# A change to a kernel

A Trainium2 kernel in Tile. Each change is traced through the code before it is run; then its result is given, and at the end why.

## The inputs

From the reference program:

~~~python
D_MODEL = 2048
BATCH = 1
SEQ = 256
DEPTH = 1
EPS = 1e-6
GLA_HEADS = 8
GLA_DV = D_MODEL // 2 // GLA_HEADS
GLA_DK = GLA_DV // 2
GLA_GATE_RANK = 16
GLA_GATE_NORMALIZER = 16.0
GLA_CHUNK = 64
MOBA_HEADS = 8
MOBA_HEAD_DIM = D_MODEL // 2 // MOBA_HEADS
MOBA_BLOCK = 256
MOBA_TOPK = 3
MOBA_QCHUNK = 32
ROPE_THETA = 500000.0
ROPE_DIMS = MOBA_HEAD_DIM // 4
PEER_HEADS = 8
PEER_N_KEYS = 128
PEER_N_EXPERTS = PEER_N_KEYS * PEER_N_KEYS
PEER_QUERY_DIM = 256
PEER_TOPK = 16
PEER_TOKEN_CHUNK = 128
IN_SPLITS = (GLA_HEADS * GLA_DK, GLA_HEADS * GLA_DK, GLA_HEADS * GLA_DV, GLA_HEADS * GLA_DV, GLA_GATE_RANK,
             MOBA_HEADS * MOBA_HEAD_DIM, MOBA_HEADS * MOBA_HEAD_DIM, MOBA_HEADS * MOBA_HEAD_DIM)
IN_WIDTH = sum(IN_SPLITS)
MIX_WIDTH = GLA_HEADS * GLA_DV + MOBA_HEADS * MOBA_HEAD_DIM
kernel_name = "hybrid_gla_moba_peer_adaln"
_drawn_inputs = setup_inputs
def setup_inputs(seed: int = 0) -> dict:
    key = jax.random.key(seed)
    ks = jax.random.split(key, 16)
    D = D_MODEL
    nrm = lambda k, shape, s: jax.random.normal(k, shape, jnp.float32) * s
    return {
        "x": nrm(ks[0], (BATCH, SEQ, D), 1.0),
        "c": nrm(ks[1], (BATCH, D), 1.0),
        "positions": jnp.broadcast_to(jnp.arange(SEQ, dtype=jnp.int32)[None, :], (BATCH, SEQ)),
        "w_ada": nrm(ks[2], (D, 6 * D), 0.5 * D ** -0.5),
        "b_ada": nrm(ks[3], (6 * D,), 0.01),
        "norm1_g": 1.0 + nrm(ks[4], (D,), 0.02),
        "w_in": nrm(ks[5], (D, IN_WIDTH), D ** -0.5),
        "gla_w_a2": nrm(ks[6], (GLA_GATE_RANK, GLA_HEADS * GLA_DK), GLA_GATE_RANK ** -0.5),
        "gla_b_a": nrm(ks[7], (GLA_HEADS * GLA_DK,), 0.1),
        "gla_norm_g": 1.0 + nrm(ks[8], (GLA_DV,), 0.02),
        "moba_q_norm_g": 1.0 + nrm(ks[9], (MOBA_HEAD_DIM,), 0.02),
        "moba_k_norm_g": 1.0 + nrm(ks[10], (MOBA_HEAD_DIM,), 0.02),
        "w_out": nrm(ks[11], (MIX_WIDTH, D), MIX_WIDTH ** -0.5),
        "norm2_g": 1.0 + nrm(ks[12], (D,), 0.02),
        "peer_w_q": nrm(ks[13], (D, PEER_HEADS * PEER_QUERY_DIM), D ** -0.5),
        "peer_sub_keys": nrm(ks[14], (PEER_HEADS, 2, PEER_N_KEYS, PEER_QUERY_DIM // 2), (PEER_QUERY_DIM // 2) ** -0.5),
        "peer_u": nrm(jax.random.fold_in(ks[15], 0), (PEER_N_EXPERTS, D), D ** -0.5),
        "peer_v": nrm(jax.random.fold_in(ks[15], 1), (PEER_N_EXPERTS, D), 1.0),
    }
def setup_inputs(seed=0):
    import zlib
    import numpy as np
    out = dict(_drawn_inputs(seed))
    spreads = {}
    factors = {'norm1_g': 3.979,
     'gla_b_a': 3.576,
     'gla_norm_g': 16.518,
     'moba_q_norm_g': 23.573,
     'moba_k_norm_g': 8.0,
     'norm2_g': 8.0}
    for name, (base, spread) in spreads.items():
        noise = np.random.default_rng([zlib.crc32(name.encode()), seed]).standard_normal(out[name].shape)
        drawn = base * np.exp(spread * noise) if base else spread * noise
        out[name] = __import__('jax').numpy.asarray(drawn.astype(out[name].dtype))
    for name, factor in factors.items():
        out[name] = (out[name] * factor).astype(out[name].dtype)
    return out
~~~

## The kernel

This version passes the check below. Parts that the changes do not touch are left out, as marked.

~~~python
import math
from contextlib import ExitStack
import numpy as np
import concourse.bass as bass
import concourse.tile as tile
from concourse import mybir
from concourse._compat import with_exitstack
F32 = mybir.dt.float32
F32R = mybir.dt.float32r
F16 = mybir.dt.float16
I32 = mybir.dt.int32
U32 = mybir.dt.uint32
AF = mybir.ActivationFunctionType
OP = mybir.AluOpType
AX = mybir.AxisListType
PSUM = bass.MemoryType.PSUM
D = 2048
T = 256
KB = D // 128
EPS = 1e-6
NJ = 128
LOPOOL = True
ADA_AT = (15, 18, 21, 24, 27, 30, 48, 51, 54, 57, 60, 80, 83, 86, 89, 92)
AHEAD = 16
EARLY = 4
ATLAST = 1
ROOM = 8
IDLE = 1
START = 2
SPLITS = 3
LOADS = 7
EARLYX = 4
WFIRST = 5
WMORE = 2
ON_V = (121,)
ANGLES = 12
SMALL = 2
FIRSTS = (8, 21, 42, 55)
ROPES = (65, 66, 69, 73)
ATTENDS = (76, 79, 79, 83, 85, 86)
GLA = 90
SILU = 98
GATE = 104
RESID = 111
LEAD = -30
SLOPE = 20
MORE = 42
GATE_SCALE = 4096.0
NEG = -3.0e38
MASKED = -1.0e30
def _pieces(value, bits, n):
    out, rest = [], value
    for _ in range(n - 1):
        e = math.floor(math.log2(abs(rest)))
        step = 2.0 ** (e - bits + 1)
        p = math.trunc(rest / step) * step
        out.append(p)
        rest -= p
    out.append(float(np.float32(rest)))
    return out
@with_exitstack
def hybrid_layer(ctx, tc, x, c, c_row, pos, w_ada, w_gate, b_cols, n1g, w_in, w_ga, wa2, ba, gla_g, q_g, k_g,
                 w_out, n2g, w_q, keys, u, v, out, dbg=None):
    nc = tc.nc
    V, S, G, P = nc.vector, nc.scalar, nc.gpsimd, nc.tensor
    consts = ctx.enter_context(tc.tile_pool(name="consts", bufs=1))
    hTp = ctx.enter_context(tc.tile_pool(name="hTp", bufs=4))
    dram = ctx.enter_context(tc.tile_pool(name="dram", bufs=1, space=bass.MemoryType.DRAM))
    ctx.enter_context(tc.manual_schedule(engines={mybir.EngineType.SP}))
    def dump(name, ap):
        if dbg and name in dbg:
            nc.sync.dma_start(out=dbg[name], in_=ap)
    def const(shape, dtype, name):
        return consts.tile(shape, dtype, name=name)
    ccol = const([128, KB], F32, "ccol")
    jp = const([128, 128], F32, "jp")
    G.iota(jp, pattern=[[1, 128]], base=0, channel_multiplier=-1, allow_small_or_imprecise_dtypes=True)
    ident = const([128, 128], F32, "ident")
    V.tensor_scalar(ident, jp, 0.0, None, op0=OP.is_equal)
    ones = const([128, 128], F32, "ones")
    V.memset(ones, 1.0)
    io128 = const([128, 128], F16, "io128")
    G.iota(io128, pattern=[[1, 128]], base=0, channel_multiplier=0, allow_small_or_imprecise_dtypes=True)
    io16 = const([128, 16], F32, "io16")
    G.iota(io16, pattern=[[1, 16]], base=0, channel_multiplier=0, allow_small_or_imprecise_dtypes=True)
    nhalf = const([128, 16], F32, "nhalf")
    V.memset(nhalf, -0.5)
# ... lines 88 to 92 left out
    def load(src, pool, width=2048):
        raw = pool.tile([128, width], F32, name="raw")
        if len(src.shape) == 3:
            nc.sync.dma_start(out=raw.rearrange("p (b n) -> p b n", b=src.shape[1]), in_=src)
        else:
            nc.sync.dma_start(out=raw, in_=src)
        return raw
    def rstd_of(pool, ss, n, width, tag):
        r = pool.tile([128, n], F32, name=tag, tag=tag)
        G.tensor_scalar(r, ss, 1.0 / width, EPS, op0=OP.mult, op1=OP.add)
        G.tensor_tensor(r, r, nhalf[:, :n], op=OP.pow)
        return r
    clock = {"PE": 0.0}
    def pe(out, lhs, rhs, **kw):
        clock["PE"] += rhs.free_size() / 1000 * (0.422 if rhs.dtype == F32R else 0.836)
        P.matmul(out, lhs, rhs, **kw)
    def mm3(ps, lh, ll, rh, rl, start, stop):
        pe(ps, lh, rh, start=start, stop=False)
        pe(ps, lh, rl, start=False, stop=False)
        pe(ps, ll, rh, start=False, stop=stop)
    sc = const([128, KB], F32, "sc")
    def ada_step(ch, b, acc, raw):
        for k in range(2):
            kb = 2 * b + k
            w = raw[:, 512 * k:512 * (k + 1)]
            if kb == 0:
                V.tensor_scalar(acc, w, sc[:, 0:1], None, op0=OP.mult)
            else:
                V.scalar_tensor_tensor(acc, w, sc[:, kb:kb + 1], acc, op0=OP.mult, op1=OP.add)
    def ada_end(ch, acc, ps):
        with tc.high_priority():
            for k in range(4):
                pe(ps[:, k:k + 1], acc[:, 128 * k:128 * (k + 1)], ones[:, 0:1], start=True, stop=True)
            V.tensor_tensor(mod[:, 4 * ch:4 * ch + 4], ps[:, 0:4], bcol[:, 4 * ch:4 * ch + 4], op=OP.add)
    def split_hi(r, pool=None, tag="hl"):
        t = (pool or hlp).tile([128, 2, 1024], F32R, name="hl", tag=tag)
        S.activation(t[:, 0], r, AF.Copy)
        return t
    def split_lo(r, t, eng):
        eng.tensor_tensor(t[:, 1], r, t[:, 0].bitcast(F32), op=OP.subtract)
        return t
    def split(r, eng):
        return split_lo(r, split_hi(r), eng)
    def shifted(k0, n, zT, which):
        full = w4([128, n, T], "full")
        for k in range(n):
            V.tensor_scalar(full[:, k], zT[:, k], acol[:, which, k0 + k:k0 + k + 1],
                            mod[:, 48 * which + k0 + k:48 * which + k0 + k + 1], op0=OP.mult, op1=OP.add)
        return full
    def hi_of(full, t=None, k0=0, n=4):
        if t is None:
            t = hTp.tile([128, 2, 4, T], F32R, name="hT")
        S.activation(t[:, 0, k0:k0 + n], full, AF.Copy)
        return t
    def lo_of(full, t, k0=0, n=4):
        V.tensor_tensor(t[:, 1, k0:k0 + n], full, t[:, 0, k0:k0 + n].bitcast(F32), op=OP.subtract)
        return t
    def a_cols(which, k0, n=4):
        V.scalar_tensor_tensor(acol[:, which, k0:k0 + n], mod[:, 48 * which + 16 + k0:48 * which + 16 + k0 + n],
                               1.0, ncol[:, which, k0:k0 + n], op0=OP.add, op1=OP.mult)
    front = ExitStack()
    pj = ctx.enter_context(tc.tile_pool(name="pj", bufs=1))
    rawp = ctx.enter_context(tc.tile_pool(name="rawp", bufs=6))
    hlp = ctx.enter_context(tc.tile_pool(name="hl1", bufs=4))
    adap = front.enter_context(tc.tile_pool(name="adap", bufs=3))
    c1 = front.enter_context(tc.tile_pool(name="c1", bufs=1))
    wk = front.enter_context(tc.tile_pool(name="wk", bufs=2))
    psA = front.enter_context(tc.tile_pool(name="psA", bufs=2, space=PSUM))
    def w4(shape, name, dtype=F32):
        return wk.tile(shape, dtype, name=name, tag="w4", bufs=3)
    def w2(shape, name, dtype=F32):
        return wk.tile(shape, dtype, name=name, tag="w2", bufs=3)
    def mm_ps(name="mm"):
        return psA.tile([128, 512], F32, name=name, tag="mm", bufs=4)
    def tp_ps(name="tp"):
        return psA.tile([128, 512], F32, name=name, tag="tp", bufs=2)
    def at_ps(name="at"):
        return psA.tile([128, 512], F32, name=name, tag="at", bufs=2)
    def big(name, slot):
        return pj.tile([128, 2048], F32, name=name, tag=f"pj{slot}")
    EN = mybir.EngineType
    ordered = ExitStack()
    ordered.enter_context(tc.manual_schedule(engines={EN.PE, EN.DVE, EN.Activation, EN.Pool}))
    def pair_of(name):
        t = hTp.tile([128, 2, 2048], F32, name=name, tag="x2", bufs=1)
        return [t[:, 0], t[:, 1]]
    scb = c1.tile([128, 2048], F32, name="scb")
    modp = c1.tile([128, 2, 80], F32, name="modp")
    crow = big("crow", 5)[0:1]
    nc.sync.dma_start(out=crow, in_=c_row)
    chunks = [0, 4, 1, 5, 2, 6, 3, 7, 8, 9, 10, 11, 12, 16, 13, 17, 14, 18, 15, 19]
    groups = [(0, 2), (16, 2), (2, 2), (18, 2)] + [(4 * ch, 4) for ch in chunks[2:]]
    columns = [(m + i, hf) for m, n in groups for i in range(n) for hf in range(2)]
    ends = {(m + n - 1, 1): slice(m, m + n) for m, n in groups}
    coming, ada = [], {"loaded": 0, "done": 0}
    def ada_load():
        if ada["loaded"] < len(columns):
            m, hf = columns[ada["loaded"]]
            coming.append((load(w_ada[m, hf], adap, 1024), m, hf))
            ada["loaded"] += 1
    def ada_op():
        if not coming:
            return
        raw, m, hf = coming.pop(0)
        V.scalar_tensor_tensor(raw, raw, 1.0, scb[:, 1024 * hf:1024 * (hf + 1)], op0=OP.mult, op1=OP.mult,
                               accum_out=modp[:, hf, m:m + 1])
        ada["done"] += 1
        ms = ends.get((m, hf))
        if ms:
            V.tensor_tensor(mod[:, ms], modp[:, 0, ms], modp[:, 1, ms], op=OP.add)
            V.tensor_tensor(mod[:, ms], mod[:, ms], bcol[:, ms], op=OP.add)
        ada_load()
    def ada_until(n):
        while ada["done"] < n:
            ada_op()
    sums = [(n, [(0, hf)]) for hf in range(2) for n in range(12)] + [(n, [(1, 0), (1, 1)]) for n in range(12)]
    sums += [(n, [(q, 0), (q, 1)]) for q in (2, 3) for n in range(6)] + [(n, [(2, 0), (2, 1), (3, 0), (3, 1)]) for n in range(6, 12)]
    items = [("in", q, n, hf, group) for n, group in sums for q, hf in group]
    items += [("out", 0, n, i) for n in range(4) for i in range(4)]
    items += [None] * IDLE
    items += [("out", 1, n, i) for n in range(4) for i in range(4)]
    weights_in = [it for it in items if it]
    raws, parts = [], []
    def w_load():
        if len(raws) < len(weights_in):
            kind, q, n, i = weights_in[len(raws)][:4]
            raws.append(load(w_in[n, q, i] if kind == "in" else w_out[q, n, i // 2, i % 2], rawp, 1024))
    def w_split(eng=G):
        if len(parts) < len(weights_in):
            parts.append(split(raws[len(parts)], eng))
    xs = pair_of("x")
    nc.sync.dma_start(out=xs[0], in_=x[0:128])
    ada_load()
# ... lines 226 to 228 left out
    for n in range(4):
        ps = mm_ps("cb")
        P.matmul(ps, ones[0:1], crow[:, 512 * n:512 * (n + 1)], start=True, stop=True)
        S.activation(scb[:, 512 * n:512 * (n + 1)], ps, AF.Silu)
    nc.sync.dma_start(out=bcol, in_=b_cols)
    nc.sync.dma_start(out=ncol[:, 0], in_=n1g)
    cmask = c1.tile([128, 128], F32, name="cmask")
    V.tensor_scalar(cmask, jp, 0.0, MASKED, op0=OP.is_gt, op1=OP.mult)
    low = c1.tile([128, 128], F32, name="low")
    V.tensor_scalar(low, jp, 0.0, 0.0625, op0=OP.is_ge, op1=OP.mult)
    V.memset(low[0:64, 64:128], 0.0)
    upp = c1.tile([128, 128], F32, name="upp")
    V.tensor_scalar(upp, jp, 0.0, 0.0625, op0=OP.is_lt, op1=OP.mult)
    V.memset(upp[64:128, 0:64], 0.0)
    allow = c1.tile([128, 128], U32, name="allow")
    V.tensor_scalar(allow, low, 0.0, None, op0=OP.is_gt)
    chunk_of = c1.tile([128, 2], F32, name="chunk_of")
# ... lines 246 to 248 left out
    ss = [wk.tile([128, 2], F32, name="ssh") for _ in range(2)]
    for i in range(START):
        ada_op()
    for tt in range(2):
        for hf in range(2):
            S.activation(w4([128, 1024], "sq"), xs[tt][:, 1024 * hf:1024 * (hf + 1)], AF.Square, accum_out=ss[tt][:, hf:hf + 1])
    rs = []
    for tt in range(2):
        V.tensor_tensor(ss[tt][:, 0:1], ss[tt][:, 0:1], ss[tt][:, 1:2], op=OP.add)
        for _ in range(2 - 2 * tt):
# ... lines 259 to 262 left out
    zTt = [hTp.tile([128, 2048], F32, name=name, tag="hT") for name in ("zTa", "zTb")]
    def turn_x(p2s):
        for p2 in p2s:
            ps = tp_ps()
            for k in range(2):
                for tt in range(2):
                    kb = 2 * p2 + k
                    P.transpose(ps[:, 256 * k + 128 * tt:256 * k + 128 * (tt + 1)], xs[tt][:, 128 * kb:128 * (kb + 1)], ident)
            S.activation(zTt[p2 // 4][:, 512 * (p2 % 4):512 * (p2 % 4 + 1)], ps, AF.Copy)
            yield
    for _ in turn_x(range(EARLYX)):
# ... lines 274 to 278 left out
    h1 = [None] * 4
    def first_h(q, k0=0, n=4):
        ada_until(16 * q + 4 * (k0 + n))
        a_cols(0, 4 * q + k0, n)
        zT4 = zTt[q // 2][:, 1024 * (q % 2):1024 * (q % 2 + 1)].rearrange("p (k t) -> p k t", k=4)
        full = shifted(4 * q + k0, n, zT4[:, k0:k0 + n], 0)
        yield
        h1[q] = hi_of(full, h1[q], k0, n)
        yield
        lo_of(full, h1[q], k0, n)
    def run(gen):
        for _ in gen:
            pass
    for _ in range(WMORE):
# ... lines 293 to 296 left out
    wa2t = c1.tile([32, 512], F32, name="wa2t")
    glag = c1.tile([128, 128], F32, name="glag")
    qkg = c1.tile([128, 2, 32], F32, name="qkg")
    qkcol = c1.tile([128, 2], F32, name="qkcol")
# ... lines 301 to 305 left out
    gahl = c1.tile([128, 2, KB * 16], F32R, name="gahl")
    ga = c1.tile([128, 2, 16], F32, name="ga")
    def small_loads():
        D_ = nc.sync
# ... lines 310 to 329 left out
    cs = c1.tile([128, 2, 2, 16], F32, name="cs")
    tabs = c1.tile([128, 2, 2, 4, 16], F32, name="tabs")
    freq = c1.tile([128, 16], F32, name="freq")
# ... lines 333 to 335 left out
    posf = c1.tile([128, 2], F32, name="posf")
    ang = c1.tile([128, 2, 2, 16], F32, name="ang")
    kk = c1.tile([128, 2, 2, 16], F32, name="kk")
    magic = 1.5 * 2.0 ** 23
    def reduce_by(a, k, period, bits, n):
        V.tensor_scalar(k, a, 1.0 / period, magic, op0=OP.mult, op1=OP.add)
        V.tensor_scalar(k, k, magic, None, op0=OP.subtract)
        for p in _pieces(period, bits, n):
            V.scalar_tensor_tensor(a, k, -p, a, op0=OP.mult, op1=OP.add)
# ... lines 345 to 364 left out
    held = {}
    def project(q, n, hf, group, part):
        first, last = (q, hf) == group[0], (q, hf) == group[-1]
        if first:
# ... lines 369 to 402 left out
    mixm = [hTp.tile([128, 2, 4, T], F32R, name="mixm", tag="hT") for _ in range(2)]
    scale = 128.0 ** -0.5
    def rope(tt, i):
# ... lines 406 to 410 left out
        ss8 = wk.tile([128, 8], F32, name="ss8")
# ... lines 412 to 434 left out
    def attend(tt, h0):
        nk, nh = tt + 1, 4 // (tt + 1)
# ... lines 437 to 447 left out
        mx = wk.tile([128, nh], F32, name="mx")
        V.tensor_reduce(mx, sm, AX.X, OP.max, negate=True)
        yield
        den = wk.tile([128, nh], F32, name="den")
# ... lines 452 to 475 left out
    gaT = c1.tile([32, T], F32, name="gaT")
    V.memset(gaT, 1.0)
    mixg = []
    def gate_silu():
        for tt in range(2):
            g2 = gg[:, 1024 * tt:1024 * (tt + 1)]
            S.activation(g2, g2, AF.Silu)
        yield
        for tt in range(2):
            g3 = gg[:, 1024 * tt:1024 * (tt + 1)].rearrange("p (h d) -> p h d", h=8)
            V.tensor_tensor(g3, g3, glag[:, None, :].to_broadcast([128, 8, 128]), op=OP.mult)
            yield
    def gla():
# ... lines 489 to 544 left out
        decs = wk.tile([128, 2, 8], F32, name="dec")
# ... lines 546 to 552 left out
        before = [states[0][:, 0], states[0][:, 1], states[1][:, 0], states[1][:, 1]]
        V.memset(before[0], 0.0)
        pas = []
        def scores(tt, par):
            pa = at_ps("pa")
            qdT, kdT = gTT[:, 1024 * tt:1024 * tt + 512], gTT[:, 1024 * tt + 512:1024 * (tt + 1)]
            rows = slice(64 * par, 64 * par + 64)
            for h in range(4):
                cols = slice(128 * h, 128 * (h + 1))
                pe(pa[:, cols], kdT[rows, cols], qdT[rows, cols], start=True, stop=True)
            return pa
        def masked(tt, par, pa):
            am = quarter(tt, par)
            V.memset(am, 0.0)
            V.copy_predicated(am.rearrange("p (h l) -> p h l", h=4), allow[:, None, :].to_broadcast([128, 4, 128]),
                              pa.rearrange("p (h l) -> p h l", h=4))
        def update(cc):
            tt, trow = cc // 2, slice(64 * (cc % 2), 64 * (cc % 2 + 1))
            pup = tp_ps("pup")
            for hh in range(8):
                rows = slice(64 * (hh % 2), 64 * (hh % 2) + 64)
                pe(pup[rows, 128 * (hh // 2):128 * (hh // 2 + 1)], quarter(tt, 3)[trow, 64 * hh:64 * (hh + 1)],
                         gv[trow, 1024 * tt + 128 * hh:1024 * tt + 128 * (hh + 1)], start=True, stop=True)
            return pup
        def updated(cc, pup):
            for hp in range(4):
                hs, dc = slice(128 * hp, 128 * (hp + 1)), 2 * hp + cc % 2
                V.scalar_tensor_tensor(before[cc + 1][:, hs], before[cc][:, hs], decs[:, cc // 2, dc:dc + 1], pup[:, hs],
                                       op0=OP.mult, op1=OP.add)
        def read(tt):
            qdT = gTT[:, 1024 * tt:1024 * tt + 512]
            po_ = [at_ps("po0"), at_ps("po1")]
            for hh in range(8):
                par, slot = hh % 2, hh // 2
                rows, ocol = slice(64 * par, 64 * par + 64), slice(128 * slot, 128 * (slot + 1))
                for cc in range(2):
                    pe(po_[par][64 * cc:64 * (cc + 1), ocol], qdT[rows, 128 * slot + 64 * cc:128 * slot + 64 * (cc + 1)],
                             before[2 * tt + cc][rows, ocol], start=True, stop=False)
                pe(po_[par][:, ocol], quarter(tt, par)[:, 128 * slot:128 * (slot + 1)],
                         gv[:, 1024 * tt + 128 * hh:1024 * tt + 128 * (hh + 1)], start=False, stop=True)
            return po_
        def taken(tt, po_):
            oo = w4([128, 8, 128], "oo")
            sq = ges[tt][:, 0:1024].rearrange("p (h d) -> p h d", h=8)
            for par in range(2):
                o3 = po_[par].rearrange("p (h d) -> p h d", h=4)
                S.activation(oo.rearrange("p (h b) d -> p b h d", b=2)[:, par], o3, AF.Copy)
                S.activation(sq.rearrange("p (h b) d -> p b h d", b=2)[:, par], o3, AF.Square)
            return oo, sq
        def normed(tt, oo, sq):
            ss8 = wk.tile([128, 8], F32, name="ss8")
# ... lines 604 to 633 left out
        mixg.extend(hTp.tile([128, 2, 4, T], F32R, name="mixg", tag="hT") for _ in range(2))
        t0 = taken(0, po0)
# ... lines 636 to 638 left out
        masked(1, 1, pas[1])
        n0 = normed(0, *t0)
        next(n0)
        yield
        po1 = read(1)
        next(n0)
        yield
        t1 = taken(1, po1)
        next(n0)
        yield
        n1 = normed(1, *t1)
        next(n1)
        run(n0)
        yield
        next(n1)
        yield
        next(n1)
        yield
        run(n1)
    ssx = c1.tile([128, 2, 4], F32, name="ssx")
    x2 = pair_of("x2")
    gate1 = []
    def gate_one():
        ada_until(96)
        gate1.append(big("gate1", 3))
        for q in range(4):
            dg = w2([128, 512], "dg")
            for k in range(4):
                V.tensor_scalar(dg[:, 128 * k:128 * (k + 1)], ident, mod[:, 32 + 4 * q + k:33 + 4 * q + k], None, op0=OP.mult)
            yield
            ps = tp_ps("g1")
            pe(ps, ones, dg, start=True, stop=True)
            S.activation(gate1[0][:, 512 * q:512 * (q + 1)], ps, AF.Copy)
    def out_project(half, n, i, part):
# ... lines 673 to 685 left out
        def after():
            for tt in range(2):
                t = x2[tt][:, ns]
                if half == 0:
                    S.activation(t, pss[tt], AF.Copy)
                else:
                    g = w2([128, 512], "gated")
                    V.tensor_tensor(g, pss[tt], gate1[0][:, ns], op=OP.mult)
                    V.tensor_tensor(t, t, g, op=OP.add)
                    S.activation(g, t, AF.Square, accum_out=ssx[:, tt, n:n + 1])
            if half == 1:
                active.append(turned(n))
        return after
    def residual():
        for n in range(4):
            ns = slice(512 * n, 512 * (n + 1))
            xr = [w2([128, 512], "xr") for _ in range(2)]
            for tt in range(2):
                S.dma_start(out=xr[tt], in_=x[128 * tt:128 * (tt + 1), ns])
            yield
            for tt in range(2):
                t = x2[tt][:, ns]
                V.tensor_tensor(t, t, gate1[0][:, ns], op=OP.mult)
                V.tensor_tensor(t, t, xr[tt], op=OP.add)
    z2 = []
    def turned(n):
        if n % 2 == 0:
            z2.append(big("z2", n).rearrange("p (k t) -> p k t", k=8))
        yield
        yield
        for k2 in range(2):
            ps = tp_ps()
            for k in range(2):
                for tt in range(2):
                    kb = 4 * n + 2 * k2 + k
                    P.transpose(ps[:, 256 * k + 128 * tt:256 * k + 128 * (tt + 1)], x2[tt][:, 128 * kb:128 * (kb + 1)], ident)
            k0 = 4 * (n % 2) + 2 * k2
            S.activation(z2[n // 2][:, k0:k0 + 2], ps.rearrange("p (k t) -> p k t", k=2), AF.Copy)
    begins = [(SMALL, small_loads()), (ANGLES, angle_steps()), (1, turn_x(range(EARLYX, 8))), (GLA, gla()), (SILU, gate_silu()), (GATE, gate_one()),
              (RESID, residual())]
# ... lines 726 to 728 left out
    active, after, at = [], None, 0
    while len(parts) < SPLITS:
        w_split()
    for step, it in enumerate(items):
        if it:
            while len(raws) < min(len(weights_in), at + LOADS):
                w_load()
            w_split(V if step in ON_V else G)
            nxt = (project if it[0] == "in" else out_project)(*it[1:], parts[at])
            at += 1
        else:
            nxt = None
        while coming and 1.456 * (len(raws) + ada["loaded"]) + LEAD < clock["PE"] + (SLOPE * step + MORE * max(0, step - 58)) / 100:
            ada_op()
        if after:
            after()
        after = nxt
        active += [g for at_, g in begins if at_ == step]
        active = [g for g in active if next(g, g) is not g]
    if after:
        after()
    for g in active:
        run(g)
    if dbg:
        for i, m in enumerate(mixg + mixm):
            dump(f"mix{i}", m.bitcast(F32))
    ktile = big("keys", 4)
    S.dma_start(out=ktile, in_=keys)
    selt = big("sel", 5)
    rs = []
    for tt in range(2):
        ss1 = wk.tile([128, 1], F32, name="ss")
        V.tensor_reduce(ss1, ssx[:, tt], AX.X, OP.add)
        rs.append(rstd_of(wk, ss1, 1, D, "rs"))
    ada_op()
# ... lines 764 to 766 left out
    rows = at_ps("rows")
    pe(rows[:, 0:T], ones, dg, start=True, stop=True)
    h2 = []
    for q in range(4):
# ... lines 771 to 773 left out
        t = hTp.tile([128, 2, 4, T], F32R, name="hT")
# ... lines 775 to 786 left out
    if dbg:
        for tt in range(2):
            dump(f"x2_{tt}", x2[tt])
        for q in range(4):
            dump(f"h2_{q}", h2[q].bitcast(F32))
# ... lines 792 to 795 left out
    def q_head(h, mid=None):
        qt = adap.tile([128, 2, T], F32, name="qt", tag="raw")
        order = [(cc, hf) for hf in range(2) for cc in range(2)] if h == 0 else [(cc, hf) for cc in range(2) for hf in range(2)]
        parts, pq = {}, {}
        for cc, hf in order:
            if h == 0 or hf == 0:
                for f in ((hf,) if h == 0 else range(2)):
                    parts[cc, f] = split(load(w_q[2 * h + cc, f], rawp, 1024), (G, V)[cc * f])
            if hf == 0:
                pq[cc] = mm_ps("pq")
        runs = [(cc, 4 * i) for i in range(4) for cc in range(2)] if h == 0 else [(cc, 4 * i) for cc in range(2) for i in range(4)]
        for cc, k0 in runs:
            for kb in range(k0, k0 + 4):
                pt_ = parts[cc, kb // 8]
                cs_ = slice(128 * (kb % 8), 128 * (kb % 8 + 1))
                hq = h2[kb // 4]
                mm3(pq[cc][:, 0:T], pt_[:, 0, cs_], pt_[:, 1, cs_], hq[:, 0, kb % 4], hq[:, 1, kb % 4], kb == 0, kb == KB - 1)
            if mid and (cc, k0) == (0, 4):
                mid()
            if k0 == 12:
                S.activation(qt[:, cc], pq[cc][:, 0:T], AF.Copy)
        return qt
    def top_k(h, qt, pair):
        ipos, indf = pair
        for tt in range(2):
            ps = at_ps("sps")
            for cc in range(2):
                P.matmul(ps[:, 128 * cc:128 * (cc + 1)], qt[:, cc, 128 * tt:128 * (tt + 1)],
                         ktile[:, 128 * (2 * h + cc):128 * (2 * h + cc + 1)], start=True, stop=True)
            tk = w4([128, 3, 256], "tk")
            sv = tk[:, 0].rearrange("p (c k) -> p c k", c=2)
# ... lines 827 to 831 left out
            val = wk.tile([128, 2, 16], F32, name="val")
            ind = wk.tile([128, 2, 16], U32, name="ind")
# ... lines 834 to 850 left out
    def pick(h, pair):
# ... lines 852 to 857 left out
        V.tensor_copy(ab[:, 0:2], rc)
        row, col, t0, t1 = (ab[:, i] for i in range(4))
        V.scalar_tensor_tensor(t0, row, 9.0, col, op0=OP.is_ge, op1=OP.mult)
        V.tensor_scalar(t1, row, 1.0, 8.0, op0=OP.is_equal, op1=OP.mult)
        V.tensor_tensor(row, row, t0, op=OP.add)
        V.tensor_tensor(col, col, t0, op=OP.subtract)
        V.tensor_scalar(row, row, 1.0, 0.0, op0=OP.subtract, op1=OP.max)
        V.tensor_tensor(col, col, t1, op=OP.add)
        eqs = []
        for tt in range(2):
            for cc in range(2):
                eq = w2([128, 2, 16, 16], "eq")
                V.tensor_tensor(eq, ab[:, cc, 32 * tt:32 * (tt + 1)].rearrange("p (h k) -> p h k", h=2)[:, :, :, None].to_broadcast([128, 2, 16, 16]),
                                io16[:, None, None, :].to_broadcast([128, 2, 16, 16]), op=OP.is_equal)
                G.tensor_tensor(eq, eq, indf[:, tt, cc, :, None, :].to_broadcast([128, 2, 16, 16]), op=OP.mult)
                eqs.append((eq, sel[:, tt, cc, 16 * h:16 * (h + 2)].rearrange("p (h k) -> p h k", h=2)))
        return eqs
    def picked(eqs):
        for eq, o in eqs:
            V.tensor_reduce(o, eq, AX.X, OP.add)
    gels = [big(f"gel{i}", i).rearrange("p (j t) -> p j t", j=8) for i in range(2)]
    def gel_of(j):
        return gels[j % AHEAD // 8][:, j % 8]
    def u_half(j, hf):
        return split(load(u[j, :, 1024 * hf:1024 * (hf + 1)], rawp, 1024), G)
    def u_steps(j, place, parts=None):
        pa = place("pa")
        for kb in range(KB):
            if kb % 8 == 0:
                part = parts[kb // 8] if parts else u_half(j, kb // 8)
            cs_ = slice(128 * (kb % 8), 128 * (kb % 8 + 1))
            hq = h2[kb // 4]
            mm3(pa[:, 0:T], part[:, 0, cs_], part[:, 1, cs_], hq[:, 0, kb % 4], hq[:, 1, kb % 4], kb == 0, kb == KB - 1)
            if kb == KB - 1:
                S.activation(gel_of(j), pa[:, 0:T], AF.Gelu)
            if kb % 2:
                yield
    def u_block(j, place, parts=None):
        for _ in u_steps(j, place, parts):
            pass
    kept = dram.tile([2, 128, 2048], F32, name="kept")
    ctx.enter_context(tc.manual_schedule(engines={mybir.EngineType.PE}))
    qts, pair, eqs = {0: q_head(0)}, None, []
    def rank(h):
        nonlocal pair, eqs
        if h % 2 == 0:
            b0 = 1280 + 192 * (h // 2 % 2)
            pair = (selt[:, b0:b0 + 64].bitcast(U32).rearrange("p (t h k) -> p t h k", t=2, h=2),
                    selt[:, b0 + 64:b0 + 192].rearrange("p (t c h k) -> p t c h k", t=2, c=2, h=2))
        top_k(h, qts.pop(h), pair)
        picked(eqs)
        eqs = pick(h - 1, pair) if h % 2 else []
    for h in range(8):
        early = h < min(ROOM, 7)
        if h < 7:
            qts[h + 1] = q_head(h + 1, (lambda: rank(h)) if early else None)
        else:
            for j in range(ATLAST):
                u_block(j, mm_ps)
        if h == 1:
            for tt in range(2):
                nc.sync.dma_start(out=kept[tt], in_=x2[tt])
        if not early:
            rank(h)
    picked(eqs)
    for j in range(ATLAST, EARLY):
        u_block(j, mm_ps)
    for tt in range(2):
        ex = wk.tile([128, 8, 16], F32, name="ex")
        V.tensor_tensor(ex, tv[tt], tv[tt][:, :, 0:1].to_broadcast([128, 8, 16]), op=OP.subtract)
        S.activation(ex, ex, AF.Exp)
        den = wk.tile([128, 8], F32, name="ss8")
        V.tensor_reduce(den, ex, AX.X, OP.add)
        V.reciprocal(den, den)
        V.tensor_tensor(sel[:, tt, 2].rearrange("p (h k) -> p h k", h=8), ex,
# ... lines 933 to 935 left out
            P.transpose(ps[:, 128 * i:128 * (i + 1)], sel[:, tt, i], ident)
        ts = slice(128 * tt, 128 * (tt + 1))
        V.tensor_copy(idx[:, :, ts], ps[:, 0:256].rearrange("p (c t) -> p c t", c=2))
        V.tensor_scalar(ghl[:, ts, 0], ps[:, 256:384], GATE_SCALE, None, op0=OP.mult)
        V.scalar_tensor_tensor(ghl[:, ts, 1], ps[:, 256:384], GATE_SCALE, ghl[:, ts, 0], op0=OP.mult, op1=OP.subtract)
        if dbg:
            dump(f"sel{tt}", sel[:, tt])
    front.close()
    gp = ctx.enter_context(tc.tile_pool(name="gp", bufs=1, reuse_waits="tile"))
    dk = ctx.enter_context(tc.tile_pool(name="dk", bufs=2, reuse_waits="tile"))
    psU = ctx.enter_context(tc.tile_pool(name="psU", bufs=1, space=PSUM, reuse_waits="tile"))
    own = [(0, 0), (1, 0), (1, 1), (2, 0), (3, 0), (3, 1)]
    banks = ["out%d%d" % o for o in own[:2]] + ["A", "rot"] + ["out%d%d" % o for o in own[2:]]
    def bank(tag, name=None, shape=(128, 512)):
        return psU.tile(list(shape), F32, name=name or tag, tag=tag)
    units = {}
    def unit(n):
        if n not in units:
            if n % 3 < 2:
                units[n] = gp.tile([128, 16, T], F32, name="G", tag=f"G{n % 3}")
            else:
                units[n] = hTp.tile([128, 16, T], F32, name="G", tag="x2", bufs=1)
        return units[n]
    def g_hot(j0, nj, t0):
        nt = 256 // nj
        eqj = dk.tile([128, nt, nj], F16, name="eqj")
        V.tensor_tensor(eqj, io128[:, None, j0:j0 + nj].to_broadcast([128, nt, nj]),
                        idx[:, 1, t0:t0 + nt, None].to_broadcast([128, nt, nj]), op=OP.is_equal)
        p2 = dk.tile([128, nt, 2, nj], F16, name="p2")
        V.tensor_tensor(p2, eqj[:, :, None, :].to_broadcast([128, nt, 2, nj]),
                        ghl[:, t0:t0 + nt, :, None].to_broadcast([128, nt, 2, nj]), op=OP.mult)
        p1 = []
        for t8 in range(nt // 8):
            p1.append(dk.tile([128, 8, 128], F16, name="p1"))
            V.tensor_tensor(p1[-1], io128[:, None, :].to_broadcast([128, 8, 128]),
                            idx[:, 0, t0 + 8 * t8:t0 + 8 * (t8 + 1), None].to_broadcast([128, 8, 128]), op=OP.is_equal)
        return j0, nj, t0, p1, p2
    def g_mm(hot, tag):
        j0, nj, t0, p1, p2 = hot
        pg = bank(tag, "pg", (128, 256 // nj, 2, nj))
        for t in range(256 // nj):
            P.matmul(pg[:, t].rearrange("p s j -> p (s j)"), p1[t // 8][:, t % 8], p2[:, t].rearrange("p s j -> p (s j)"),
                     start=True, stop=True)
        return j0, nj, t0, pg
    def g_sum(j0, nj, t0, pg):
        for n in range(nj // 16):
            V.tensor_reduce(unit(j0 // 16 + n)[:, :, t0:t0 + 256 // nj],
                            pg[:, :, :, 16 * n:16 * (n + 1)].rearrange("p t s j -> p j t s"), AX.X, OP.add)
    for t in banks:
        bank(t)
    unit(0)
    def rest():
        for j in range(EARLY, AHEAD - 1):
            yield from u_steps(j, lambda name: bank(("A", "out30")[j % 2], name))
    steps, total, done = rest(), 8 * (AHEAD - 1 - EARLY), 0
    for ch in range(16):
        g_sum(*g_mm(g_hot(0, 16, 16 * ch), ("rot", "out31")[ch % 2]))
        while done < total * (ch + 1) // 16:
            next(steps)
            done += 1
    pout, acc = {}, {}
    for o in own:
        pout[o] = bank("out%d%d" % o)
    order = [(0, 1), (0, 0), (1, 0), (2, 1), (1, 1), (2, 0), (3, 0), (3, 1)]
    accs = big("accs", 5)
    for o in order:
        if o not in pout:
            acc[o] = accs[:, 512 * len(acc):512 * (len(acc) + 1)]
    parts, wts, pending = {}, {}, None
    def v_hi(j, hf):
        raw = load(v[j, :, 1024 * hf:1024 * (hf + 1)], rawp, 1024)
        parts[j, hf] = split_hi(raw, *((pj, f"pj{2 + (2 * j + hf) % 3}") if j < NJ - 1 else ()))
        return raw
    def weights(j, raw):
        wf = dk.tile([128, T], F32, name="wf")
        V.scalar_tensor_tensor(wf, gel_of(j), 1.0 / GATE_SCALE, unit(j // 16)[:, j % 16], op0=OP.mult, op1=OP.mult)
        wt = dk.tile([128, 2, T], F32R, name="wt")
        S.activation(wt[:, 0], wf, AF.Copy)
        split_lo(raw, parts[j, 0], V)
        V.tensor_tensor(wt[:, 1], wf, wt[:, 0].bitcast(F32), op=OP.subtract)
        wts[j] = wt
    groups = {0: (16, 32), 32: (48, 32), 64: (80, 32), 96: (112, 16)}
    def pieces(step):
        if step // 32 * 32 not in groups or step % 32 >= 16:
            return [None, None]
        j0, nj = groups[step // 32 * 32]
        t0 = 16 * (step % 32)
        return [lambda t=t0 + 256 // nj * i: g_hot(j0, nj, t) for i in range(nj // 16)] + [None] * (2 - nj // 16)
    first, second = pieces(0)
    pending, later = g_mm(first(), "rot"), second()
    ctx.enter_context(tc.manual_schedule(engines={mybir.EngineType.DVE, mybir.EngineType.Activation}))
    ups = {}
    def u_prep(j):
        if j < NJ:
            ups[j] = [u_half(j, hf) for hf in range(2)]
    u_prep(AHEAD - 1)
    weights(0, v_hi(0, 0))
    gate2 = None
    for j in range(NJ - 1):
        raws = [v_hi(j, 1)]
        u_prep(j + AHEAD)
        if j + 2 < NJ:
            raws.append(v_hi(j + 1, 0))
        if j + AHEAD - 1 < NJ:
            u_block(j + AHEAD - 1, lambda name: bank("A", name), ups.pop(j + AHEAD - 1))
        first, second = pieces(j + 1)
        if pending:
            g_sum(*pending)
            pending = None
        q = j - (NJ - 14)
        if j == NJ - 16:
            back = pair_of("back")
            for tt in range(2):
                nc.sync.dma_start(out=back[tt], in_=kept[tt])
        if 0 <= q < 4:
            if q == 0:
                gate2 = gp.tile([128, 2048], F32, name="gate2", tag="G0")
            dg = dk.tile([128, 512], F32, name="ada_acc", bufs=1)
            for k in range(4):
                V.tensor_scalar(dg[:, 128 * k:128 * (k + 1)], ident, mod[:, 80 + 4 * q + k:81 + 4 * q + k], None, op0=OP.mult)
            ps = bank("A", "g2")
            P.matmul(ps, ones, dg, start=True, stop=True)
            S.activation(gate2[:, 512 * q:512 * (q + 1)], ps, AF.Copy)
        split_lo(raws[0], parts[j, 1], G if second and LOPOOL else V)
        hot = first and first()
        wt = wts.pop(j)
        for i, (n, tt) in enumerate(order):
            js = [(j, wt)] if j < NJ - 2 else [(j, wt), (j + 1, wts[j + 1])]
            if (n, tt) in pout:
                ps, st, sp = pout[n, tt], j == 0, j == NJ - 2
            else:
                ps, st, sp = bank("rot"), True, True
            rs, ts = slice(512 * (n % 2), 512 * (n % 2 + 1)), slice(128 * tt, 128 * (tt + 1))
            for j_, w_ in js:
                pt_ = parts[j_, n // 2]
                mm3(ps, w_[:, 0, ts], w_[:, 1, ts], pt_[:, 0, rs], pt_[:, 1, rs], st and j_ == j, sp and j_ == js[-1][0])
            if (n, tt) in acc:
                if j == 0:
                    V.tensor_copy(acc[n, tt], ps)
                else:
                    V.tensor_tensor(acc[n, tt], acc[n, tt], ps, op=OP.add)
            if j == NJ - 2:
                ns = slice(512 * n, 512 * (n + 1))
                if i % 4 == 0:
                    fin = big("fin", i // 4)
                f = fin[:, 512 * (i % 4):512 * (i % 4 + 1)]
                V.tensor_tensor(f, acc[n, tt] if (n, tt) in acc else ps, gate2[:, ns], op=OP.mult)
                (G, V)[i % 2].tensor_tensor(f, f, back[tt][:, ns], op=OP.add)
                nc.sync.dma_start(out=out[128 * tt:128 * (tt + 1), ns], in_=f)
            if i == 1 and later:
                later = g_mm(later, "A")
            if i == 1 and j + 2 < NJ and not later:
                weights(j + 1, raws[1])
            if i == 3 and later:
                g_sum(*later)
                weights(j + 1, raws[1])
        later = None
        if hot:
            pending = g_mm(hot, "rot")
        later = second and second()
        if j == NJ - 3:
            raws = [v_hi(NJ - 1, hf) for hf in range(2)]
            weights(NJ - 1, raws[0])
            split_lo(raws[1], parts[NJ - 1, 1], G)
        if j - 1 in ADA_AT and ADA_AT.index(j - 1) % 4 == 3:
            ada_end(20 + ADA_AT.index(j - 1) // 4, ada["acc"], bank("rot", "ada_ps"))
        if j in ADA_AT:
            a = ADA_AT.index(j)
            if a % 4 == 0:
                ada["acc"] = dk.tile([128, 512], F32, name="ada_acc", bufs=1)
            for k in range(2):
                ada_step(a // 4, 2 * (a % 4) + k, ada["acc"], load(w_gate[a // 4, 2 * (a % 4) + k], rawp, 1024))
def layout(inputs):
    a = {k: np.asarray(v) for k, v in inputs.items()}
    cc = np.ascontiguousarray
    cols = lambda t: cc(t.reshape(-1, 128).T)
    w_in = a["w_in"]
    main = np.concatenate([w_in[:, 3088:6160], w_in[:, 0:3072]], axis=1)
    return {
        "x": cc(a["x"].reshape(T, D)),
        "c": cc(a["c"].reshape(128, KB)),
        "c_row": cc(a["c"].reshape(1, D)),
        "pos": cc(a["positions"].reshape(2, 128).T),
        "w_ada": cc(a["w_ada"][:, :10240].reshape(2, 1024, 80, 128).transpose(2, 0, 3, 1)),
        "w_gate": cc(a["w_ada"][:, 10240:].reshape(128, 8, 2, 4, 512).transpose(3, 1, 0, 2, 4)).reshape(4, 8, 128, 1024),
        "b_cols": cols(a["b_ada"]),
        "n1g": cols(a["norm1_g"]),
        "w_in": cc(main.reshape(4, 2, 2, 128, 12, 512).transpose(4, 0, 1, 3, 2, 5)).reshape(12, 4, 2, 128, 1024),
        "w_ga": cc(w_in[:, 3072:3088].reshape(KB, 128, 16).transpose(1, 0, 2)).reshape(128, KB * 16),
        "wa2": cc(a["gla_w_a2"]),
        "ba": cc(a["gla_b_a"].reshape(1, 512)),
        "gla_g": cc(a["gla_norm_g"].reshape(1, 128)),
        "q_g": cc(a["moba_q_norm_g"].reshape(1, 128)),
        "k_g": cc(a["moba_k_norm_g"].reshape(1, 128)),
        "w_out": cc(a["w_out"].reshape(2, 2, 2, 2, 128, 4, 512)[::-1].transpose(0, 5, 1, 2, 4, 3, 6)).reshape(2, 4, 2, 2, 128, 1024),
        "n2g": cols(a["norm2_g"]),
        "w_q": cc(a["peer_w_q"].reshape(2, 8, 128, 16, 128).transpose(3, 0, 2, 1, 4)).reshape(16, 2, 128, 1024),
        "keys": cc(a["peer_sub_keys"].reshape(16, 128, 128).transpose(2, 0, 1)).reshape(128, 2048),
        "u": cc(a["peer_u"].reshape(128, 128, KB, 128).transpose(1, 3, 2, 0)).reshape(128, 128, 2048),
        "v": cc(a["peer_v"].reshape(128, 128, D).transpose(1, 0, 2)),
    }
def kernel(**inputs):
# ... lines 1138 to 1141 left out
    for name, a in layout(inputs).items():
        arrays[f"in_{name}_dram"] = a
        args.append(nc.dram_tensor(f"in_{name}_dram", a.shape, mybir.dt.from_np(a.dtype), kind="ExternalInput").ap())
    args.append(nc.dram_tensor("out_0_dram", (T, D), F32, kind="ExternalOutput").ap())
# ... lines 1146 to 1150 left out
~~~

## The check

Each version is built for the chip and then run in the instruction-level simulator with its race detector on. The run must end, and the outputs must be finite and agree with the reference within bounds. A version can fail by a data race, a semaphore race, a deadlock, NaN or inf, wrong values, a read of memory that it has not written, or a refusal by the build. The simulator fills memory that was never written with NaN and refuses most reads of bytes that still belong to an earlier tile. Tile gives a tile its slot at its first write; tiles of one tag take their slots in the order in which the code first writes them, while other ready work may be reordered; a deadlock over slots is found when the kernel is built.

## Change 1, to the kernel above

~~~diff
--- before.py
+++ after.py
@@ -19,8 +19,8 @@
 KB = D // 128
 EPS = 1e-6
 NJ = 128
-LOPOOL = True
-ADA_AT = (15, 18, 21, 24, 27, 30, 48, 51, 54, 57, 60, 80, 83, 86, 89, 92)
+GROUPS = ((0, 16), (16, 24), (40, 24), (64, 24), (88, 24), (112, 16))
+HEAD = 4
 AHEAD = 16
 EARLY = 4
 ATLAST = 1
@@ -879,7 +879,7 @@
     def gel_of(j):
         return gels[j % AHEAD // 8][:, j % 8]
     def u_half(j, hf):
-        return split(load(u[j, :, 1024 * hf:1024 * (hf + 1)], rawp, 1024), G)
+        return split(load(u[j, :, 1024 * hf:1024 * (hf + 1)], rawp, 1024), G if j < EARLY else V)
     def u_steps(j, place, parts=None):
         pa = place("pa")
         for kb in range(KB):
@@ -948,16 +948,22 @@
     banks = ["out%d%d" % o for o in own[:2]] + ["A", "rot"] + ["out%d%d" % o for o in own[2:]]
     def bank(tag, name=None, shape=(128, 512)):
         return psU.tile(list(shape), F32, name=name or tag, tag=tag)
-    units = {}
-    def unit(n):
-        if n not in units:
-            if n % 3 < 2:
-                units[n] = gp.tile([128, 16, T], F32, name="G", tag=f"G{n % 3}")
+    group_of = [n for n, (_, nj) in enumerate(GROUPS) for _ in range(nj)]
+    gates = {}
+    def gates_of(n):
+        if n not in gates:
+            if n % 2:
+                gates[n] = [(0, 16, hTp.tile([128, 16, T], F32, name="G", tag="x2", bufs=1)),
+                            (16, 8, pj.tile([128, 8, T], F32, name="G", tag="pj5"))]
             else:
-                units[n] = hTp.tile([128, 16, T], F32, name="G", tag="x2", bufs=1)
-        return units[n]
-    def g_hot(j0, nj, t0):
-        nt = 256 // nj
+                gates[n] = [(0, 24, gp.tile([128, 24, T], F32, name="G", tag="G"))]
+        return gates[n]
+    def gate_of(j):
+        n = group_of[j]
+        k = j - GROUPS[n][0]
+        return next(t[:, k - k0] for k0, nk, t in gates_of(n) if k0 <= k < k0 + nk)
+    def g_hot(n, t0, nt):
+        j0, nj = GROUPS[n]
         eqj = dk.tile([128, nt, nj], F16, name="eqj")
         V.tensor_tensor(eqj, io128[:, None, j0:j0 + nj].to_broadcast([128, nt, nj]),
                         idx[:, 1, t0:t0 + nt, None].to_broadcast([128, nt, nj]), op=OP.is_equal)
@@ -969,38 +975,31 @@
             p1.append(dk.tile([128, 8, 128], F16, name="p1"))
             V.tensor_tensor(p1[-1], io128[:, None, :].to_broadcast([128, 8, 128]),
                             idx[:, 0, t0 + 8 * t8:t0 + 8 * (t8 + 1), None].to_broadcast([128, 8, 128]), op=OP.is_equal)
-        return j0, nj, t0, p1, p2
+        return n, t0, nt, p1, p2
     def g_mm(hot, tag):
-        j0, nj, t0, p1, p2 = hot
-        pg = bank(tag, "pg", (128, 256 // nj, 2, nj))
-        for t in range(256 // nj):
+        n, t0, nt, p1, p2 = hot
+        pg = bank(tag, "pg", (128, nt, 2, GROUPS[n][1]))
+        for t in range(nt):
             P.matmul(pg[:, t].rearrange("p s j -> p (s j)"), p1[t // 8][:, t % 8], p2[:, t].rearrange("p s j -> p (s j)"),
                      start=True, stop=True)
-        return j0, nj, t0, pg
-    def g_sum(j0, nj, t0, pg):
-        for n in range(nj // 16):
-            V.tensor_reduce(unit(j0 // 16 + n)[:, :, t0:t0 + 256 // nj],
-                            pg[:, :, :, 16 * n:16 * (n + 1)].rearrange("p t s j -> p j t s"), AX.X, OP.add)
+        return n, t0, nt, pg
+    def g_sum(n, t0, nt, pg):
+        for k0, nk, t in gates_of(n):
+            nk = min(nk, GROUPS[n][1] - k0)
+            if nk > 0:
+                V.tensor_reduce(t[:, 0:nk, t0:t0 + nt], pg[:, :, :, k0:k0 + nk].rearrange("p t s j -> p j t s"), AX.X, OP.add)
     for t in banks:
         bank(t)
-    unit(0)
+    gates_of(0)
     def rest():
         for j in range(EARLY, AHEAD - 1):
             yield from u_steps(j, lambda name: bank(("A", "out30")[j % 2], name))
     steps, total, done = rest(), 8 * (AHEAD - 1 - EARLY), 0
     for ch in range(16):
-        g_sum(*g_mm(g_hot(0, 16, 16 * ch), ("rot", "out31")[ch % 2]))
+        g_sum(*g_mm(g_hot(0, 16 * ch, 16), ("rot", "out31")[ch % 2]))
         while done < total * (ch + 1) // 16:
             next(steps)
             done += 1
-    pout, acc = {}, {}
-    for o in own:
-        pout[o] = bank("out%d%d" % o)
-    order = [(0, 1), (0, 0), (1, 0), (2, 1), (1, 1), (2, 0), (3, 0), (3, 1)]
-    accs = big("accs", 5)
-    for o in order:
-        if o not in pout:
-            acc[o] = accs[:, 512 * len(acc):512 * (len(acc) + 1)]
     parts, wts, pending = {}, {}, None
     def v_hi(j, hf):
         raw = load(v[j, :, 1024 * hf:1024 * (hf + 1)], rawp, 1024)
@@ -1008,21 +1007,39 @@
         return raw
     def weights(j, raw):
         wf = dk.tile([128, T], F32, name="wf")
-        V.scalar_tensor_tensor(wf, gel_of(j), 1.0 / GATE_SCALE, unit(j // 16)[:, j % 16], op0=OP.mult, op1=OP.mult)
+        V.scalar_tensor_tensor(wf, gel_of(j), 1.0 / GATE_SCALE, gate_of(j), op0=OP.mult, op1=OP.mult)
         wt = dk.tile([128, 2, T], F32R, name="wt")
         S.activation(wt[:, 0], wf, AF.Copy)
         split_lo(raw, parts[j, 0], V)
         V.tensor_tensor(wt[:, 1], wf, wt[:, 0].bitcast(F32), op=OP.subtract)
         wts[j] = wt
-    groups = {0: (16, 32), 32: (48, 32), 64: (80, 32), 96: (112, 16)}
+    calls = {}
+    for n in range(1, len(GROUPS)):
+        nt = 8 if GROUPS[n][1] > 16 else 16
+        todo = [(n, t0, nt) for t0 in range(0, T, nt)]
+        steps = list(range(GROUPS[n - 1][0], GROUPS[n][0] - 1))
+        if n == 1:
+            todo = todo[HEAD:]
+        for i, step in enumerate(steps):
+            calls[step] = todo[len(todo) * i // len(steps):len(todo) * (i + 1) // len(steps)]
+            assert len(calls[step]) <= 2
+    light = [j for j in range(14, NJ - 20) if len(calls.get(j, ())) < 2]
+    ada_at = {light[i * len(light) // 32]: i for i in range(32)}
     def pieces(step):
-        if step // 32 * 32 not in groups or step % 32 >= 16:
-            return [None, None]
-        j0, nj = groups[step // 32 * 32]
-        t0 = 16 * (step % 32)
-        return [lambda t=t0 + 256 // nj * i: g_hot(j0, nj, t) for i in range(nj // 16)] + [None] * (2 - nj // 16)
+        c = calls.get(step, [])
+        return [(lambda a=a: g_hot(*a)) for a in c] + [None] * (2 - len(c))
+    for i in range(HEAD):
+        g_sum(*g_mm(g_hot(1, 8 * i, 8), ("rot", "out31")[i % 2]))
+    pout, acc = {}, {}
+    for o in own:
+        pout[o] = bank("out%d%d" % o)
+    order = [(0, 1), (0, 0), (1, 0), (2, 1), (1, 1), (2, 0), (3, 0), (3, 1)]
+    accs = dk.tile([128, 1024], F32, name="accs", bufs=1)
+    for o in order:
+        if o not in pout:
+            acc[o] = accs[:, 512 * len(acc):512 * (len(acc) + 1)]
     first, second = pieces(0)
-    pending, later = g_mm(first(), "rot"), second()
+    pending, later = g_mm(first(), "rot"), second and second()
     ctx.enter_context(tc.manual_schedule(engines={mybir.EngineType.DVE, mybir.EngineType.Activation}))
     ups = {}
     def u_prep(j):
@@ -1030,7 +1047,6 @@
             ups[j] = [u_half(j, hf) for hf in range(2)]
     u_prep(AHEAD - 1)
     weights(0, v_hi(0, 0))
-    gate2 = None
     for j in range(NJ - 1):
         raws = [v_hi(j, 1)]
         u_prep(j + AHEAD)
@@ -1042,21 +1058,22 @@
         if pending:
             g_sum(*pending)
             pending = None
+        if j - 1 in ada_at and ada_at[j - 1] % 8 == 7:
+            ada_end(20 + ada_at[j - 1] // 8, ada["acc"], bank("rot", "ada_ps"))
         q = j - (NJ - 14)
         if j == NJ - 16:
-            back = pair_of("back")
+            last = gp.tile([128, 3, 2048], F32, name="back", tag="G")
+            back, gate2 = [last[:, 0], last[:, 1]], last[:, 2]
             for tt in range(2):
                 nc.sync.dma_start(out=back[tt], in_=kept[tt])
         if 0 <= q < 4:
-            if q == 0:
-                gate2 = gp.tile([128, 2048], F32, name="gate2", tag="G0")
             dg = dk.tile([128, 512], F32, name="ada_acc", bufs=1)
             for k in range(4):
                 V.tensor_scalar(dg[:, 128 * k:128 * (k + 1)], ident, mod[:, 80 + 4 * q + k:81 + 4 * q + k], None, op0=OP.mult)
             ps = bank("A", "g2")
             P.matmul(ps, ones, dg, start=True, stop=True)
             S.activation(gate2[:, 512 * q:512 * (q + 1)], ps, AF.Copy)
-        split_lo(raws[0], parts[j, 1], G if second and LOPOOL else V)
+        split_lo(raws[0], parts[j, 1], V)
         hot = first and first()
         wt = wts.pop(j)
         for i, (n, tt) in enumerate(order):
@@ -1096,15 +1113,12 @@
         if j == NJ - 3:
             raws = [v_hi(NJ - 1, hf) for hf in range(2)]
             weights(NJ - 1, raws[0])
-            split_lo(raws[1], parts[NJ - 1, 1], G)
-        if j - 1 in ADA_AT and ADA_AT.index(j - 1) % 4 == 3:
-            ada_end(20 + ADA_AT.index(j - 1) // 4, ada["acc"], bank("rot", "ada_ps"))
-        if j in ADA_AT:
-            a = ADA_AT.index(j)
-            if a % 4 == 0:
+            split_lo(raws[1], parts[NJ - 1, 1], V)
+        if j in ada_at:
+            n, b = divmod(ada_at[j], 8)
+            if b == 0:
                 ada["acc"] = dk.tile([128, 512], F32, name="ada_acc", bufs=1)
-            for k in range(2):
-                ada_step(a // 4, 2 * (a % 4) + k, ada["acc"], load(w_gate[a // 4, 2 * (a % 4) + k], rawp, 1024))
+            ada_step(n, b, ada["acc"], load(w_gate[n, b], rawp, 1024))
 def layout(inputs):
     a = {k: np.asarray(v) for k, v in inputs.items()}
     cc = np.ascontiguousarray
~~~

### Trace

1. Hunks in order.
- Constants: `LOPOOL` and `ADA_AT` go; `GROUPS` (0,16),(16,24),(40,24),(64,24),(88,24),(112,16) and `HEAD = 4` come.
- `u_half`: the low split moves from G to V for j >= 4.
- `unit` becomes `gates_of`/`gate_of`: even groups in gp tag "G" (24 planes), odd ones in hTp "x2" (16) plus pj "pj5" (8).
- `g_hot`/`g_mm`/`g_sum` take (n, t0, nt); `gates_of(0)`.
- `pout`/`acc` move below the HEAD calls; `accs` moves from pj5 to dk.
- `calls`, `light`, `ada_at` are new and the body of `pieces` is rewritten; HEAD uses banks rot and out31.
- `ada_end` moves ahead of the main matmuls; `back` and `gate2` share one gp "G" tile; the low splits of v go to V; one `ada_step` per chosen j.

2. Coverage of GROUPS. 16+24+24+24+24+16 = 128, so `group_of` has an entry for every j. `todo` for n=1 has 32 calls of nt=8; HEAD performs t0 = 0, 8, 16, 24 and `todo[HEAD:]` starts at 32. No token is missed or repeated.

3. `calls`. n=1: steps 0..14 (15), 28 calls; calls[0] = todo[0:1], calls[1] = todo[1:3], calls[14] = todo[26:28]. n=2,3,4: 23 steps (16..38, 40..62, 64..86), 32 calls, at most 2. n=5: 88..110, 16 calls of nt=16, at most 1. The assert holds. calls[0] has one member, so `second` is None; `second and second()` closes that.

4. Are gates summed before `weights` reads them? Calls of step s are built in iteration s-1 and summed in iteration s, either at `g_sum(*pending)` or at i == 3. Group 1 ends at 14; `weights(16)` runs in iteration 15. Group 2 ends at 38, `weights(40)` in 39. Group 3 ends at 62, read in 63. Group 4 ends at 86, read in 87. Group 5 ends at 110, `weights(112)` in 111. All are written first.

5. Slot reuse. gp "G": group 0 is last read by `weights(15)` in iteration 14, group 2 first written in 16. Group 2 last read in 62 (`weights(63)`), group 4 written from 64. Group 4 last read in 110, `back` written at j = 112. x2/pj5: group 1 last read in 38, group 3 written from 40; group 3 last read in 86, group 5 from 89. In every case the old reader precedes the new writer on DVE, or SP waits for a DVE read already in order.

6. Old holders at HEAD. x2 held the residual pair; `kept` was stored from it at h == 1 and no printed read follows. pj5 held `sel`, whose printed reads end with the transposes and copies into idx and ghl. Could idx or ghl lie in pj5? Their allocation is not printed, but the old code wrote `accs` into pj5 at j == 0 while `g_hot` read idx and ghl up to step 111. Living in pj5 would have held that slot past the `accs` write, a deadlock when the old kernel was built, so they are elsewhere; the same argument applies to x2, where unit(2) was written from step 0.

7. Unwritten planes. Group 0 fills 16 of 24 planes and `gate_of` reads k < 16. Group 5 has `nk = min(8, 0) = 0` for pj5, so that tile is never written or read. `for t in banks: bank(t)` already makes never-accessed tiles, and nothing asks for pj5 later.

8. Shapes and PSUM. nt=8, nj=24: 8*2*24 = 384 fp32 = 1536 bytes, within one 2 KiB bank. nt=16, nj=16: 512 fp32 exactly. Each matmul writes 48 or 32 columns with start=True; the Trainium skill's PSUM page says start clears written bits but not data, and nothing accumulates here, so the packing is sound. The reduce reads j, t, s (three free dims) and writes j, t. For k0=16 the slice is 16:24, legal. Column slices of io128 start at 16, 40, 64, 88, 112.

9. Space. gp goes from 32 to 24 KiB per partition; accs adds 4 KiB to dk. eqj stays at most 512 B, p2 1024 B, p1 2048 B. `back` is 3*2048*4 = 24576 B, equal to 24*256*4. The pj5 tile is 8*256*4 = 8192 B, the same as before. The net shrinks by 4 KiB.

10. dk slots. Tags eqj, p2, p1 have two. Iteration j makes hot, then later at its end. The hot of j+1 needs the slot of hot j, whose `g_mm` ended iteration j. The later of j+1 needs the slot of the older later, whose `g_mm` is at i == 1 of j+1, before it. Group 5 takes two p1 tiles per hot, but one hot per iteration, multiplied at that iteration's end. No cycle.

11. DVE now does the u splits in a fixed order. In iteration j ACT does `v_hi(j, 1)` (slot of parts (j-1, 0)), two u highs, then `v_hi(j+1, 0)` (slot of (j-1, 1)). These wait for PE's iteration j-1, whose DVE inputs (`weights`, acc adds, hot) all precede. hl has 4 slots: u(j+16) takes those of u(j+14), read by `u_block` in iteration j-1. For j=0, u(14) was read in `rest`. DVE waits only on earlier work.

12. Raw slots: 6, with loads v, u, u, v and sometimes one gate piece per iteration. The load six back belongs to the previous iteration or the one before, or is an early u of this one with its DVE split already ahead. The first trip, a middle trip at 50 and the end at 125 (two v loads for 127, into hl, idle since `u_block(127)` at 112) all drain.

13. `ada_at`. range(14, 108) has 94 steps; one double at 14 and 9 each in three groups leave 66 light ones. i*66//32 is distinct with spacing at least 2, and the last index 63 is j = 105. `divmod(.., 8)` gives w_gate[0..3, 0..7], matching layout (4, 8, ...). Each `ada_step` covers kb = 2b, 2b+1, with kb == 0 initialising at b == 0. The last `ada_end(23)` is at 106; mod columns 80..95 are read from j = 114.

14. Does `ada_end` on "rot" deadlock with a pending gate product? Its matmuls follow `g_sum(*pending)` in code, so the holder of rot is released by an earlier DVE instruction. PE before it has only `u_block`, fed by splits of iteration j-1 and bank A freed by the Gelu of the previous `u_block`. The next `rot` write waits for the mod add, already issued. The old position, after `g_mm(hot, "rot")`, would cycle; the new one does not. ada_acc (one slot) is retaken at least two iterations after the last piece, past `ada_end`.

15. Banks around HEAD. rot and out31 alternate and each is summed; `pout` tiles are made after. `rest()` uses A and out30 and is exhausted: total = 88 steps, done reaches 88. Rebinding `steps` comes after that.

16. Names. `back`, `gate2` are bound at 112, first used at 114 and 126. No printed line still uses `unit`, `LOPOOL` or `ADA_AT`. project, out_project, pick and the others are partly left out and this change does not edit them.

17. Weighing. No fault was found. The riskiest new access is the reuse of gp "G" and x2/pj5 between groups under a fixed DVE order; it is closed by `range(GROUPS[n - 1][0], GROUPS[n][0] - 1)`, which starts writes after the old group's last read and ends them before the first new read. The second, `ada_end` on rot, is closed by its place after `g_sum(*pending)`. The forecast is a pass.

Verdict before the run: it passes the check (chance of passing: 88 in 100).

### Result

The version passed the check. It also gave the right result on a Trainium2 chip.

## Why change 1 passed

A near version deadlocked:

~~~text
DeadlockException: Deadlock detected!
Tile raw_15603 (needed by I-15604, InstDMACopy from kernel.py::98) is waiting for a slot of tag 'raw' (without tag= or offset=, a tile's tag is its name) of pool 'rawp' (bufs=6); all of that tag's slots are held by raw_15469, raw_15473, raw_15478, raw_15483, raw_15594, raw_15598.
Tile ada_ps_15463 (needed by I-15464, InstMatmult from kernel.py::108) is waiting for a slot of tag 'rot' of pool 'psU' (bufs=1); all of that tag's slots are held by pg_15454.
If the tiles on a line above must be live at the same time, raise bufs= for their tag or give some of them another tag.
  line 1160, in kernel: with tile.TileContext(nc) as tc:
~~~

From that version to this one:

~~~diff
--- before.py
+++ after.py
@@ -1059,4 +1059,6 @@
             g_sum(*pending)
             pending = None
+        if j - 1 in ada_at and ada_at[j - 1] % 8 == 7:
+            ada_end(20 + ada_at[j - 1] // 8, ada["acc"], bank("rot", "ada_ps"))
         q = j - (NJ - 14)
         if j == NJ - 16:
@@ -1113,6 +1115,4 @@
             weights(NJ - 1, raws[0])
             split_lo(raws[1], parts[NJ - 1, 1], V)
-        if j - 1 in ada_at and ada_at[j - 1] % 8 == 7:
-            ada_end(20 + ada_at[j - 1] // 8, ada["acc"], bank("rot", "ada_ps"))
         if j in ada_at:
             n, b = divmod(ada_at[j], 8)
~~~

The riskiest place is the single `rot` bank. A `pg` tile written by `pending = g_mm(hot, "rot")` is released only by `g_sum(*pending)` in the next iteration, on a DVE queue kept in code order by `manual_schedule`.

The near version called `ada_end(..., bank("rot", "ada_ps"))` after that `g_mm`. The matmul of `ada_ps_15463` waits for `pg_15454`. The add into `mod`, which needs that matmul, stands ahead of the `g_sum` that would free `pg_15454`, so the cycle closes. The `raw` line is likely its consequence: DVE stops splitting, and the six slots fill.

By the code, `light` first puts an end beside a live `hot` at j = 64: `ada_at[63]` is 15, and `pieces(65)` holds a call. The end at 38 is harmless, since `pieces(39)` is empty.

This version calls `ada_end` straight after `g_sum(*pending)`. `rot` is then already released by an earlier DVE instruction, and the `mod` add precedes the next use of `rot`.

The original kernel kept the late position safely. Its ends fell at 25, 52, 81 and 93, where `step % 32 >= 16` made `hot` None.

The deciding rule, one slot per tag and release by a later in-order instruction, comes from the code and the message.

The trace in hindsight. The forecast was right. Step 14 decided it: it named the cycle of the old position and the line that removes it, as the near version's message confirms.

Step 12 is false in "or is an early u of this one": an iteration makes at most five loads (v, u, u, v, one gate piece), so the load six back always lies in an earlier iteration. Its "the previous iteration or the one before" fails near the end too: for j = 112 to 124 an iteration makes only the two v loads, so from j = 114 to 124 the load six back is three iterations old, which is only safer. Step 16 is false, read in order, in "first used at 114 and 126": `back` is filled by DMA at 112 and read at 126, while `gate2` is written at 114.

Step 6 placed idx and ghl, whose allocation is left out, by inference from the old writes to pj5 and x2. The pass supports that placement and settles the slot doubts of steps 10 to 12 for the build.

To carry over. When a rescheduling change lets a helper borrow a single-slot PSUM tag in iterations where a product is pending on it, check that the pending tile's release precedes the helper's own instructions on the in-order DVE queue.
